# A change to a kernel

A Trainium2 kernel in raw Bass. Each change is traced through the code before it is run; then its result is given, and at the end why.

## The inputs

From the reference program:

~~~python
D_MODEL = 1024
BATCH = 1
SEQ = 512
DEPTH = 1
MEM_LEN = 256
HG_HEADS = 4
HG_DK = 128
HG_DV = 128
HG_WIDTH = HG_HEADS * HG_DV
HG_CHUNK = 64
SG_GROUPS = 4
SG_DIM = 128
SG_WIDTH = SG_GROUPS * SG_DIM
SG_CHUNK = 128
MIX_WIDTH = HG_WIDTH + SG_WIDTH
IN_WIDTH = 4 * HG_WIDTH + 2 * SG_WIDTH
X_HEADS = 4
X_HEAD_DIM = D_MODEL // X_HEADS
D_FF = 2816
ALPHA = (2.0 * DEPTH) ** 0.25
BETA = (8.0 * DEPTH) ** -0.25
LN_EPS = 1e-5
HEAD_DIM = 64
N_Q_HEADS = 8
N_KV_HEADS = 2
Q_PER_KV = N_Q_HEADS // N_KV_HEADS
ATTN_WIDTH = N_Q_HEADS * HEAD_DIM
KV_WIDTH = N_KV_HEADS * HEAD_DIM
ROPE_PAIRS = HEAD_DIM // 4
ROPE_THETA = 10000.0
Q_BLOCK = 128
POOL_WINDOWS = (2, 4, 8, 16)
N_POOL_GROUPS = len(POOL_WINDOWS)
POOL_WIDTH = D_MODEL - ATTN_WIDTH
POOL_GROUP_DIM = POOL_WIDTH // N_POOL_GROUPS
MIX_WIDTH_2 = ATTN_WIDTH + POOL_WIDTH
IN_WIDTH_2 = ATTN_WIDTH + 2 * KV_WIDTH + POOL_WIDTH
D_FF_2 = ((8 * D_MODEL // 3 + 255) // 256) * 256
GRID_W = 64
EPS = 1e-6
def setup_inputs(seed=0):
    out = dict(first_inputs(seed))
    for name, value in second_inputs(seed + 1).items():
        if name != "x":
            out[name + "_2"] = value
    return out
def setup_inputs(seed=0):
    import zlib
    import numpy as np
    out = dict(_drawn_inputs(seed))
    spreads = {}
    factors = {'ln1_b': 4.378,
     'hg_norm_g': 4.742,
     'sg_ln_g': 6.535,
     'sg_ln_b': 8.0,
     'sg_b_s': 4.916,
     'ln2_b': 5.184,
     'mem_ln_g': 8.0,
     'mem_ln_b': 8.0,
     'ln3_b': 5.337,
     'ln4_b': 5.355,
     'q_norm_g_2': 8.0,
     'k_norm_g_2': 8.0,
     'pool_b_2': 5.959,
     'pool_scale_2': 2.829,
     'norm2_g_2': 3.077}
    for name, (base, spread) in spreads.items():
        noise = np.random.default_rng([zlib.crc32(name.encode()), seed]).standard_normal(out[name].shape)
        drawn = base * np.exp(spread * noise) if base else spread * noise
        out[name] = __import__('jax').numpy.asarray(drawn.astype(out[name].dtype))
    for name, factor in factors.items():
        out[name] = (out[name] * factor).astype(out[name].dtype)
    return out
~~~

## The kernel

This version passes the check below. Parts that the changes do not touch are left out, as marked.

~~~python
from contextlib import ExitStack
import numpy as np
import concourse.bass as bass
from concourse import mybir
F32 = mybir.dt.float32
F32R = mybir.dt.float32r
I32 = mybir.dt.int32
ACT = mybir.ActivationFunctionType
ALU = mybir.AluOpType
AX = mybir.AxisListType
P = 128
T = 512
D = 1024
KD = D // P
# ... lines 15 to 19 left out
SG = 4
# ... lines 21 to 30 left out
BANKS = 4
AHEAD = 3
HALF = T // 2
COLS = (slice(0, HALF), slice(HALF, T))
# ... lines 35 to 38 left out
V_POOLB, V_POOLS, V_HGN, V_LB, V_QN, V_KN, V_SGG, V_SGB, V_ROWS = 96, 100, 104, 105, 113, 114, 115, 119, 123
# ... lines 40 to 76 left out
def build(nc, A, out):
    ctx = ExitStack()
    with ctx:
        def sem(name):
            return ctx.enter_context(nc.semaphore(name))
# ... lines 82 to 89 left out
        bank = [ctx.enter_context(nc.psum_tensor(f"bank{i}", [P, T], F32)) for i in range(8)]
# ... lines 91 to 100 left out
        wT = sb("wT", [P, SG, P])
# ... lines 102 to 135 left out
        wsin = take("wsin", [P, SG, P])
# ... lines 137 to 139 left out
        mu = take("mu", [P, SG, T])
        mv = take("mv", [P, SG, T])
# ... lines 142 to 150 left out
        sgb = take("sgb", [P, 2, T])
# ... lines 152 to 156 left out
        shi = take("shi", [P, SG, T], F32R)
        take = region(WORK + 48 * KB)
        slo = take("slo", [P, SG, T], F32R)
# ... lines 160 to 209 left out
        def vcol(row):
            return vecs[:, row:row + 1]
# ... lines 212 to 216 left out
        def add(name, kind, K, n, src, width=P):
# ... lines 218 to 222 left out
        def add_ffn(name, wg, wu, wd):
            t0 = 0
            for part, n in enumerate(PARTS):
                def up(tile, odd, t0=t0):
                    return cols(wu if odd else wg, 0, KD, tile + t0)
                add(f"{name}_up{part}", "up", KD, 2 * n, up)
                add(f"{name}_down{part}", "down", n, KD, lambda j, t0=t0, n=n: cols(wd, t0, n, j))
# ... lines 230 to 233 left out
        add("in", "lin", KD, 24, lambda j: cols(A["w_in"][0], 0, KD, IN_ORDER[j]))
        add("out", "lin", KD, KD, lambda j: cols(A["w_out"][0], 0, KD, j))
        add("mk", "lin", KD, KD, lambda j: cols(A["xa_w_k"][0], 0, KD, j))
        add("mv", "lin", KD, KD, lambda j: A["xa_w_v"][0].rearrange("(k p) f -> p k f", p=P)[
            :, 2 * (j % 4):2 * (j % 4) + 2, j // 4 * T:(j // 4 + 1) * T], T)
        add("xq", "lin", KD, KD, lambda j: cols(A["xa_w_q"][0], 0, KD, j))
        add("xo", "lin", KD, KD, lambda j: cols(A["xa_w_o"][0], 0, KD, j))
        add_ffn("f2", A["ffn2_w_gate"][0], A["ffn2_w_up"][0], A["ffn2_w_down"][0])
        add("in2", "lin", KD, 10, lambda j: cols(A["w_in_2"][0], 0, KD, IN2_ORDER[j]))
        add("out2", "lin", KD, KD, lambda j: cols(A["w_out_2"][0], 0, KD, j))
# ... lines 244 to 254 left out
        block_done = sem("block_done")
        hidden_hi = sem("hidden_hi")
        bank_free = sem("bank_free")
# ... lines 258 to 271 left out
        class NormSignals:
            def __init__(self, s, norms=0, operands=0):
# ... lines 274 to 280 left out
                self.var = Signal(s["variance"], 2 * norms)
# ... lines 282 to 287 left out
        half_sems = {n: sem(f"half_{n}") for n in (
            "first_half_product", "first_half_added", "squares", "sums", "mean", "mean_of_squares", "mean_squared", "variance",
# ... lines 290 to 293 left out
        HALVED = {"ln1": NormSignals(half_sems), "ln3": NormSignals(half_sems, 1, 1), "ln4": NormSignals(half_sems, 2),
# ... lines 295 to 306 left out
            def link(ins):
                n[0] += 1
                ins.then_inc(s, 1)
                eng.wait_ge(s, n[0])
            return link
        POOL, DVE = 0, 1
        DVE_SPLITS = ("out", "mk", "mv", "xq", "xo", "in2", "out2")
# ... lines 314 to 321 left out
        def plain(ph, j):
            return ph.base + j
        def freed(ph, j):
            return plain(ph, j) + 1
# ... lines 326 to 347 left out
        def quarter(p):
            return slice(p * D // 4, (p + 1) * D // 4)
# ... lines 350 to 360 left out
                eng.wait_ge(hi_quarter, 2 * p + b + 1)
            else:
                eng.wait_ge(hi_ready, b + 1)
        def split_quarter_lo(eng, b, p):
            wait_quarter_hi(eng, b, p)
            eng.tensor_tensor(wlo[:, b, quarter(p)], wraw[:, b, quarter(p)], whi[:, b, quarter(p)],
                              ALU.subtract).then_inc(lo_quarter[b] if p < 3 else LO[b][0], 1)
        def wait_quarter_lo(eng, b, p):
            if p < 3:
                eng.wait_ge(lo_quarter[b], p + 1)
            else:
                eng.wait_ge(*LO[b])
        def act_weights(eng, b):
            if b >= len(blocks):
                return
            split_hi(eng, b)
        def pool_weights(eng, b):
            if b >= len(blocks):
                return
            if lo_owner(b) == POOL:
                split_lo(eng, b)
        def dve_weights(eng, b):
            if b >= len(blocks):
                return
# ... lines 385 to 394 stand in the diff
        def multiply(eng, ph, j, xhi, xlo, width=T):
            b = ph.base + j
            o = bank_of(ph, j)[:, 0:width]
            eng.wait_ge(hi_ready, b + 1)
            wait_bank(eng, ph, j)
            for k in range(ph.K):
                w = whi[:, b % 4, k * P:(k + 1) * P]
                eng.matmul(o, w, xhi[:, k, :], start=(k == 0), stop=False)
                eng.matmul(o, w, xlo[:, k, :], start=False, stop=False)
            eng.wait_ge(*LO[b])
            for k in range(ph.K):
                mm = eng.matmul(o, wlo[:, b % RAW, k * P:(k + 1) * P], xhi[:, k, :],
                                start=False, stop=(k == ph.K - 1))
            mm.then_inc(block_done, 1)
        def multiply_two(eng, ph, xhi, xlo, width, ready, order=None):
            eng.wait_ge(hi_ready, ph.base + 2)
            for j in range(2):
                wait_bank(eng, ph, j)
                eng.wait_ge(*LO[ph.base + j])
            for n, k in enumerate(order or range(ph.K)):
                hi = HI_OF.get(ph.name.split("_")[0])
                if hi is None:
                    eng.wait_ge(*ready(n))
                else:
# ... lines 419 to 450 left out
        def wait_block(eng, ph, j):
            eng.wait_ge(block_done, plain(ph, j) + 1)
        NORMS = {"ln1": (True, V_LN1G, V_LN1B), "ln2": (True, V_LN2G, V_LN2B),
                 "ln3": (True, V_LN3G, V_LN3B), "ln4": (True, V_LN4G, V_LN4B),
# ... lines 455 to 458 left out
        HALF_MEAN = {norm: (4, 6) for norm in ("ln1", "ln3", "ln4")}
        HALF_SQ = {"ln1": (5, 7), "ln3": (5, 7), "ln4": (5, 7), "rms1": (bank_number(phases["in2"], 2), 4), "rms2": (5, 7)}
# ... lines 461 to 489 left out
            for name, makers in MAKERS.items():
                for i, m in enumerate(makers):
                    n[m] += 1
                    if name == layer and i == k:
                        return (act_pool, act_dve)[m], n[m]
        def by(layer, k):
            return MAKERS[layer][k]
        HI_OF = {"out": 0, "xq": 8}
        SUM_STEPS = KD - 1
        s_ident = sem("identity_loaded")
        s_x = [sem(f"x_loaded{i}") for i in range(4)]
        s_mem, s_const, s_vec, s_ws, s_rows = (sem(n) for n in
                                                    ("mem_loaded", "consts_loaded", "vectors_loaded",
                                                     "spatial_loaded", "rows_loaded"))
        s_masks = sem("masks_loaded")
        s_fT = sem("scores_turned")
        s_fold = sem("scores_turned_taken")
        s_xT = sem("x_transposed")
        s_xhi = sem("x_hi")
        s_xres = sem("x_residual")
        s_vT0 = sem("vectors_transposed")
        s_vecs = sem("vectors_ready")
        s_lbe = sem("bound_exps")
        s_wsT = sem("spatial_transposed")
# ... lines 514 to 519 stand in the diff
        s_fg = sem("forget_ready")
        s_lf = sem("log_forget")
        s_cum = sem("cum_ready")
        s_ivT = sem("values_transposed")
        s_ivc = sem("values_copied")
        s_arg = sem("decay_args")
        s_dexp = sem("decays")
        s_qk = sem("scaled_qk")
        s_smm = sem("score_products")
        s_put = sem("scores_put")
        s_az = sem("scores_zeroed")
        s_ebd = sem("exp_cum")
        s_kd = sem("key_decay_args")
        s_kde = sem("key_decays")
        s_ke = sem("end_keys")
        s_keT = sem("end_keys_transposed")
        s_kec = sem("end_keys_copied")
        s_um = sem("state_products")
        s_st = sem("states_ready")
        s_om = sem("outputs_product")
        s_osq = sem("outputs_squared")
        s_oss = sem("outputs_square_sum")
        s_ors = sem("outputs_rstd")
        s_on = sem("outputs_normed")
# ... lines 544 to 570 left out
        s_kxh = sem("memory_keys_hi")
# ... lines 572 to 595 left out
        IN_ORDER = ([FZ0 + h for h in range(HG)] + [Q0, IV0, Q0 + 1, IV0 + 1, V0, V0 + 1, V0 + 2, Q0 + 2, IV0 + 2,
                                                    Q0 + 3, IV0 + 3, V0 + 3]
                    + [U0 + g for g in range(SG)] + [G0 + h for h in range(HG)])
# ... lines 599 to 627 left out
        for g, (at, b) in enumerate(((11, 6), (15, 6), (19, 6), (21, 4))):
            if g == SG - 1:
# ... lines 630 to 651 left out
        def in_dst(c):
# ... lines 653 to 655 left out
            return split({IV0: ivt[:, n % 2, :], G0: mg[:, n, :], U0: mu[:, n % SG, :], V0: mv[:, n % SG, :]}[group])
# ... lines 657 to 699 left out
        def rows_of(h):
            return slice(HD * (h % 2), HD * (h % 2) + HD), slice(HD * (1 - h % 2), HD * (1 - h % 2) + HD)
# ... lines 702 to 706 left out
        def _(sp):
# ... lines 708 to 711 left out
            for part in range(4):
                at = slice(part * D // 4, (part + 1) * D // 4)
# ... lines 714 to 726 left out
            vec_rows(V_SGG, A["sg_ln_g"][0], SG)
            vec_rows(V_SGB, A["sg_ln_b"][0], SG)
# ... lines 729 to 749 left out
            sp.dma_start(sgb[:, 0, :], A["sg_b_s"].rearrange("o g c -> o (g c)").broadcast_to([P, T])).then_inc(s_rows, 16)
# ... lines 751 to 758 left out
            for name in ("mk", "mv", "xq", "xo"):
# ... lines 760 to 787 left out
        def _(act):
# ... lines 789 to 802 left out
            def square_tile(ph, norm, j, h=None):
                s, at = HALVED[norm], slice(0, T) if h is None else COLS[h]
                if h == 0:
                    act.wait_ge(*s.added.at(j - 3))
                else:
                    act.wait_ge(bank_free, freed(ph, j))
                if j >= 2:
                    act.wait_ge(*s.sums.at(sum_number(j - 2, h or 0)))
                act.activation(square[:, j % 2, at], res[:, j, at], ACT.Square).then_inc(s.squares.sem, 1)
            def mean_square(norm, h):
                act.wait_ge(*HALVED[norm].mean.at(h + 1))
                act.activation(var[:, 0, COLS[h]], mean_half(norm, h), ACT.Square).then_inc(HALVED[norm].mean_sq.sem, 1)
            def rstd_half(norm, h):
# ... lines 816 to 823 left out
                act.activation(square_half_mean(norm, h), rstd[:, at], ACT.Exp, scale=-0.5).then_inc(s.rstd.sem, 1)
            def affine(norm, h, k):
                s, at = HALVED[norm], COLS[h]
                g, b = vcol(NORMS[norm][1] + k), vcol(NORMS[norm][2] + k)
                act.wait_ge(*s.scaled.at(8 * h + k + 1))
                if norm != "ln4":
                    act.activation(ahi[:, k, at], res[:, k, at], ACT.Identity, bias=b, scale=g).then_inc(s.hi.sem, 1)
                act.activation(res[:, k, at], res[:, k, at], ACT.Identity, bias=b, scale=g).then_inc(s.normed.sem, 1)
            def square_normed(h, k):
# ... lines 833 to 835 left out
                act.wait_ge(*HALVED["ln4"].normed.at(8 * h + k + 1))
# ... lines 837 to 841 left out
            def tail(ph, norm):
                for j in range(4):
                    hi_stream(ph, j)
                    square_tile(ph, norm, j)
                hi_stream(ph, 4)
                for j in range(4, KD):
                    square_tile(ph, norm, j, 0)
                square_tile(ph, norm, 4, 1)
            def layer_norm_halves(ph, nx, norm):
                tail(ph, norm)
                mean_square(norm, 0)
# ... lines 853 to 856 left out
                square_tile(ph, norm, 5, 1)
# ... lines 858 to 860 left out
                square_tile(ph, norm, 6, 1)
                affine(norm, 0, 4)
                square_tile(ph, norm, 7, 1)
# ... lines 864 to 867 left out
                mean_square(norm, 1)
# ... lines 869 to 872 left out
            def scale_norm_halves(ph, nx, norm):
                tail(ph, norm)
                rstd_half(norm, 0)
                hi_stream(ph, 5)
                cast(norm, 0, 0)
                cast(norm, 0, 1)
                square_tile(ph, norm, 5, 1)
                hi_stream(ph, 6)
                cast(norm, 0, 2)
                cast(norm, 0, 3)
                square_tile(ph, norm, 6, 1)
                hi_stream(ph, 7)
                cast(norm, 0, 4)
                square_tile(ph, norm, 7, 1)
                for k in range(5, KD):
                    cast(norm, 0, k)
                hi_stream(nx, 0)
                rstd_half(norm, 1)
                for k in range(KD):
                    cast(norm, 1, k)
            def two_norms_halves(ph, nx):
                tail(ph, "ln4")
                mean_square("ln4", 0)
                hi_stream(ph, 5)
                rstd_half("ln4", 0)
                for k in range(KD):
# ... lines 899 to 918 stand in the diff
                    square_normed(1, k)
                    if k == 1:
                        hi_stream(nx, 0)
                rstd_half("rms1", 1)
                for k in range(KD):
                    cast("rms1", 1, k)
            def use_logs():
                act.preload_act_table_set("natural_log_exp_and_others")
            def second_norm(m):
                if m == 2:
                    act.wait_ge(stat_mean, 1)
                    act.activation(var[:, 0, :], mean_of("ln2"), ACT.Square).then_inc(mean_sq, 1)
                    act.wait_ge(var_ready, 1)
                    link(act.activation(rstd[:, :], var[:, 1, :], ACT.Ln, bias=small[:, S_EPS5:S_EPS5 + 1]))
                    act.activation(square_mean_of("ln2"), rstd[:, :], ACT.Exp, scale=-0.5).then_inc(rstd_ready, 1)
                if m - 1 in LN2_AT:
                    k = LN2_AT[m - 1]
                    act.wait_ge(scaled, k + 1)
                    g, b = vcol(V_LN2G + k), vcol(V_LN2B + k)
                    act.activation(ahi[:, k, :], res[:, k, :], ACT.Identity, bias=b, scale=g).then_inc(hi_act, 1)
                    act.activation(res[:, k, :], res[:, k, :], ACT.Identity, bias=b, scale=g).then_inc(normed, 1)
            def ffn(name, last, once=None):
                for part in range(len(PARTS)):
                    ph = phases[f"{name}_up{part}"]
# ... lines 943 to 971 left out
            def mixer(kind, n):
                if kind == "forget":
# ... lines 974 to 976 left out
                    act.activation(keys(n), split(at), ACT.Sigmoid, scale=-1.0).then_inc(bank_free, 1)
# ... lines 978 to 999 left out
                elif kind == "normed":
                    act.wait_ge(s_oss, n + 1)
                    link(act.activation(ors[:, :], bank[7][:, :], ACT.Ln, bias=small[:, S_EPS5:S_EPS5 + 1]))
                    act.activation(ors[:, :], ors[:, :], ACT.Exp, scale=-0.5).then_inc(s_ors, 1)
                elif kind == "gelu":
                    wait_in(act, V0 + n if n < SG else U0 + n - SG)
                    x = mv[:, n, :] if n < SG else mu[:, n - SG, :]
# ... lines 1007 to 1009 left out
                elif kind == "centre":
                    act.wait_ge(s_sgv, n + 1)
                    link(act.activation(sgr[:, :], sgmv[:, :, 1], ACT.Ln, bias=small[:, S_EPS5:S_EPS5 + 1]))
                    act.activation(sgr[:, :], sgr[:, :], ACT.Exp, scale=-0.5).then_inc(s_sgr, 1)
                elif kind == "silu":
                    wait_in(act, G0 + n)
                    act.activation(mg[:, n, :], mg[:, n, :], ACT.Silu).then_inc(s_act2, 1)
            def operand_hi(first, last):
                for k in OUT_TILES[first:last]:
                    wait_mixed(act, k)
                    act.copy(split(out_hi(k)), mixed(k)).then_inc(hi_act, 1)
            act.preload_act_table_set("sigmoid_and_others")
            for n, tasks in enumerate(plan):
                if 1 <= n <= 2:
                    hi_stream(phases["in"], n)
                if n >= 22:
                    hi_stream(phases["in"], n - 1)
                if n == 23:
                    operand_hi(0, EARLY)
                for task in tasks:
                    mixer(*task)
                if 2 < n < 21:
                    hi_stream(phases["in"], n)
                if n >= 4:
                    if IN_ORDER[n] in (IV0 + 2, IV0 + 3):
# ... lines 1035 to 1040 stand in the diff
                    act.copy(accT[:, :], bank[7][:, 0:HALF]).then_inc(s_fold, 1)
            hi_stream(phases["in"], 23)
            operand_hi(EARLY, 5)
            mixer("silu", 3)
            operand_hi(5, KD)
            use_logs()
            for j in range(KD):
                hi_stream(phases["out"], j)
                square_res(j, phases["out"])
                if j == MEM_AT:
                    act.wait_ge(s_mv, 1)
                    link(act.activation(mrs[:, :], mmv[:, :, 1], ACT.Ln, bias=small[:, S_EPS5:S_EPS5 + 1]))
                    act.activation(mrs[:, :], mrs[:, :], ACT.Exp, scale=-0.5).then_inc(s_mr, 1)
                if j == MEM_AT + 1:
                    for k in range(KD):
                        act.wait_ge(s_ma, k + 1)
                        act.copy(mhi[:, k, :], mval[:, k % MVAL, :]).then_inc(s_mh, 1)
            def key_hi(j):
                wait_block(act, phases["mk"], j)
                act.activation(kxhi[:, j, :], bank_of(phases["mk"], j)[:, 0:MEM], ACT.Identity, scale=(D // XH) ** -0.5).then_inc(s_kxh, 1)
            def query_hi(j):
                wait_block(act, phases["xq"], j)
                act.copy(qxhi[:, j, :], bank_of(phases["xq"], j)[:, :]).then_inc(s_qxh, 1)
            def value_hi(half):
                wait_block(act, phases["mv"], 4 * half + 3)
                for m in range(MT):
                    act.copy(vxhi[:, m, half * T:(half + 1) * T], bank[2 * half + m][:, :]).then_inc(s_vxh, 1)
            for m in range(2 * KD):
                if 1 <= m <= KD:
                    key_hi(m - 1)
                hi_stream(phases["mk"], m)
# ... lines 1072 to 1124 left out
            def prepare(kind, j):
# ... lines 1126 to 1128 left out
                elif kind == "rstd":
                    act.wait_ge(s_hss, j + 1)
                    link(act.activation(r2[:, j % 2, :], bank[4 + j % 2][:, :], ACT.Ln, bias=small[:, S_EPS6:S_EPS6 + 1]))
                    act.activation(r2[:, j % 2, :], r2[:, j % 2, :], ACT.Exp, scale=-0.5).then_inc(s_hrs, 1)
                elif kind == "stack":
                    act.wait_ge(s_hr, j + 1)
                    for n in range(2):
                        own = slice(HD * n, HD * n + HD)
# ... lines 1137 to 1154 left out
            def invert_sums(h):
# ... lines 1156 to 1160 left out
                act.activation(rinv[own, h % 2, :], rinv[other, h % 2, :], ACT.Exp, scale=-1.0).then_inc(s_si, 1)
# ... lines 1162 to 1187 left out
        def _(pool):
# ... lines 1189 to 1197 left out
            def tail(ph, nx, norm):
                for j in range(6):
                    lo_stream(ph, j)
                if norm == "rms1":
                    lo_stream(ph, 6)
                    for k in range(KD):
                        if SQUARED_BY[0][k] == POOL:
                            pool.wait_ge(*HALVED["ln4"].normed.at(k + 1))
                            pool.tensor_tensor(squares[:, k, COLS[0]], res[:, k, COLS[0]], res[:, k, COLS[0]], ALU.mult).then_inc(squared_pool, 1)
# ... lines 1207 to 1271 left out
            for name in ("mk", "mv", "xq"):
# ... lines 1273 to 1278 left out
            for n, g in enumerate(POOL_ORDER):
# ... lines 1280 to 1284 left out
                for lv in range(g + 1):
# ... lines 1286 to 1290 left out
                    link(pool.tensor_tensor(dst[:, lo:lo + wide], src[:, a0:a0 + wide], src[:, a1:a1 + wide], ALU.add))
                    src = dst
                pool.wait_ge(s_rcn[n % 2], 16 * (n // 2 + 1))
                link(pool.tensor_tensor(src[:, 8:8 + T], src[:, 8:8 + T], rcnt[:, n % 2, :], ALU.mult))
# ... lines 1295 to 1298 left out
        def _(dve):
# ... lines 1300 to 1307 left out
            def hidden(ph, j, t0, scale):
# ... lines 1309 to 1313 left out
                dve.scalar_tensor_tensor(out=hval[:, tile % 2, :], in0=gate[:, tile % 2, :], scalar=scale,
                                         in1=bank_of(ph, j)[:, :], op0=ALU.mult, op1=ALU.mult).then_inc(value_done, 1)
# ... lines 1316 to 1318 left out
            def add_res(ph, j, scale):
                wait_block(dve, ph, j)
                dve.scalar_tensor_tensor(out=res[:, j, :], in0=res[:, j, :], scalar=scale,
                                         in1=bank_of(ph, j)[:, :], op0=ALU.mult, op1=ALU.add).then_inc(bank_free, 1)
            def add_sums(j):
# ... lines 1324 to 1329 left out
                dve.tensor_tensor(sum1[:, :], last[0], res[:, j, :], ALU.add)
                dve.tensor_tensor(sum2[:, :], last[1], square[:, j % 2, :], ALU.add).then_inc(sums_done, 1)
            def second_norm(m):
# ... lines 1333 to 1340 left out
                if m in LN2_AT:
# ... lines 1342 to 1344 left out
                    dve.tensor_tensor(res[:, k, :], res[:, k, :], square_mean_of("ln2"), ALU.mult).then_inc(scaled, 1)
# ... lines 1346 to 1349 left out
            def add_half(ph, norm, j, h, scale):
# ... lines 1351 to 1355 left out
                i = dve.scalar_tensor_tensor(out=res[:, j, at], in0=res[:, j, at], scalar=scale,
                                             in1=bank_of(ph, j)[:, at], op0=ALU.mult, op1=ALU.add)
# ... lines 1358 to 1361 left out
            def sum_tile(norm, j, h=None):
                s, at = HALVED[norm], slice(0, T) if h is None else COLS[h]
# ... lines 1364 to 1367 left out
                if NORMS[norm][0]:
                    dve.tensor_tensor(sum1[:, at], last[0], res[:, j, at], ALU.add)
                dve.tensor_tensor(sum2[:, at], last[1], square[:, j % 2, at], ALU.add).then_inc(s.sums.sem, 1)
            def variance(norm, h):
                s, at = HALVED[norm], COLS[h]
                dve.wait_ge(*s.sq.at(h + 1))
                dve.wait_ge(*s.mean_sq.at(h + 1))
                both = square_half_mean(norm, h)
                link(dve.tensor_tensor(both, both, var[:, 0, at], ALU.subtract))
                dve.tensor_scalar(var[:, 1, at], both, 0.0, None, ALU.max).then_inc(s.var.sem, 1)
# ... lines 1378 to 1380 left out
            def scale_tile(norm, h, k):
                s, at = HALVED[norm], COLS[h]
                dve.wait_ge(*s.rstd.at(h + 1))
                dve.tensor_tensor(res[:, k, at], res[:, k, at], square_half_mean(norm, h), ALU.mult).then_inc(s.scaled.sem, 1)
            def standardise(norm, h, k):
                centre(norm, h, k)
                scale_tile(norm, h, k)
            def rescale(norm, h, k):
                s, at = HALVED[norm], COLS[h]
                dve.wait_ge(*s.rstd.at(h + 1))
                if norm == "rms1":
                    dve.wait_ge(*HALVED["ln4"].normed.at(8 * h + k + 1))
                if k >= 4:
                    dve.wait_ge(*low_half(norm, h, k - 4))
                dve.scalar_tensor_tensor(out=scaled_tile(k)[:, at], in0=res[:, k, at], scalar=vcol(NORMS[norm][1] + k),
                                         in1=square_half_mean(norm, h), op0=ALU.mult, op1=ALU.mult).then_inc(s.scaled.sem, 1)
# ... lines 1397 to 1419 left out
            def layer_norm_halves(ph, nx, norm, alpha):
                tail(ph, norm, alpha)
                variance(norm, 0)
# ... lines 1423 to 1428 left out
                standardise(norm, 0, 2)
                low(norm, 0, 0)
                sum_tile(norm, 5, 1)
                standardise(norm, 0, 3)
                standardise(norm, 0, 4)
# ... lines 1434 to 1436 left out
                standardise(norm, 0, 5)
                sum_tile(norm, 6, 1)
                standardise(norm, 0, 6)
                add_half(ph, norm, 7, 1, alpha)
                standardise(norm, 0, 7)
# ... lines 1442 to 1444 left out
                variance(norm, 1)
# ... lines 1446 to 1449 left out
                for k in range(2, KD):
                    standardise(norm, 1, k)
# ... lines 1452 to 1466 left out
                lo_stream(ph, 7)
                rescale(norm, 0, 4)
                sum_tile(norm, 6, 1)
                rescale(norm, 0, 5)
                low(norm, 0, 4)
                add_half(ph, norm, 7, 1, alpha)
                rescale(norm, 0, 6)
                rescale(norm, 0, 7)
                low(norm, 0, 6)
                lo_stream(nx, 0)
                for k in range(KD):
                    rescale(norm, 1, k)
                    if k:
                        low(norm, 1, k - 1)
                low(norm, 1, KD - 1)
            def two_norms_halves(ph, nx, alpha):
                tail(ph, "ln4", alpha)
                variance("ln4", 0)
                centre("ln4", 0, 0)
                centre("ln4", 0, 1)
                scale_tile("ln4", 0, 0)
                scale_tile("ln4", 0, 1)
                add_half(ph, "ln4", 5, 1, alpha)
# ... lines 1490 to 1507 stand in the diff
                    if SQUARED_BY[1][k] == DVE:
                        dve.wait_ge(*HALVED["ln4"].normed.at(8 + k + 1))
                        dve.tensor_tensor(squares[:, k, COLS[1]], res[:, k, COLS[1]], res[:, k, COLS[1]], ALU.mult).then_inc(squared_dve, 1)
                for k in range(KD):
                    rescale("rms1", 1, k)
                    if k >= 1:
                        low("rms1", 1, k - 1)
            def ffn(name, alpha, scale, last, once=None):
                for part in range(len(PARTS)):
                    ph = phases[f"{name}_up{part}"]
                    t0 = part_tile0(ph.name)
                    for j in range(ph.n):
                        if j % 2:
                            hidden(ph, j, t0, scale)
                        if j or ph.base == 0 or part:
                            lo_stream(ph, j)
                    if once and part == 0:
                        once()
                    ph = phases[f"{name}_down{part}"]
                    if last and part == len(PARTS) - 1:
                        last(ph)
                        return
                    for j in range(KD):
# ... lines 1531 to 1552 left out
            def vectors():
                dve.wait_ge(s_vT0, 1)
                link(dve.tensor_copy(vecs[:, 0:V_ROWS], bank[4][:, 0:V_ROWS]))
                link(dve.tensor_scalar(vcol(V_QN), vcol(V_QN), HD ** -0.5, None, ALU.mult))
# ... lines 1557 to 1562 left out
                dve.copy_predicated(wT[:, :, :], cmask[:, :, :].broadcast_to([P, SG, P]),
                                    bank[5][:, :].rearrange("p (g t) -> p g t", g=SG)).then_inc(s_wTr, 1)
                dve.wait_ge(s_lbe, 1)
                link(dve.tensor_tensor(small[:, S_OML:S_OML + 4], small[:, S_E0:S_E0 + 4], small[:, S_E1:S_E1 + 4], ALU.add))
                link(dve.reciprocal(small[:, S_OML:S_OML + 4], small[:, S_OML:S_OML + 4]))
                link(dve.tensor_tensor(small[:, S_LB:S_LB + 4], small[:, S_E0:S_E0 + 4], small[:, S_OML:S_OML + 4], ALU.mult))
                link(dve.tensor_scalar(small[:, S_OML:S_OML + 4], small[:, S_LB:S_LB + 4], -1.0, 1.0, ALU.mult, ALU.add))
            ffn("f1", ALPHA, 0.5, lambda ph: layer_norm_halves(ph, phases["in"], "ln1", 1.0), vectors)
            def level_scale(s):
# ... lines 1572 to 1578 left out
                dve.tensor_tensor(halves(level_w[:, e % 2, :], lv), runs(k, 0, HALF + c, c), runs(d, 0, HALF + c, c), ALU.mult)
                dve.tensor_tensor(halves(level_x[:, e % 2, :], lv), runs(q, c, 3 * HALF - c, c), runs(d, c, HALF - c, c),
                                  ALU.mult).then_inc(s_qk, 1)
# ... lines 1582 to 1597 left out
            def mixer(kind, n):
                if kind == "forget":
                    lb, oml = small[:, S_LB + n:S_LB + n + 1], small[:, S_OML + n:S_OML + n + 1]
                    dve.wait_ge(bank_free, freed(phases["in"], n))
                    link(dve.tensor_scalar(cum[:, n, :], cum[:, n, :], oml, lb, ALU.mult, ALU.add))
                    link(dve.tensor_scalar(cum[:, n, :], cum[:, n, :], 2.0 ** -60, None, ALU.max))
                    dve.tensor_scalar(keys(n), keys(n), oml, None, ALU.mult).then_inc(s_fg, 1)
                elif kind == "scan":
                    dve.wait_ge(s_masks, 48)
                    dve.wait_ge(s_lf, n + 1)
                    dve.tensor_tensor_scan(cum[:, n, :], restart[:, :], cum[:, n, :], 0.0, ALU.mult, ALU.add).then_inc(s_cum, 1)
# ... lines 1609 to 1617 left out
                elif kind == "ends":
# ... lines 1619 to 1625 left out
                    link(dve.tensor_tensor(split(qe[:, :]), queries(n), split(eb[:, :]), ALU.mult))
                    dve.wait_ge(s_kde, n + 1)
                    dve.tensor_tensor(kend[:, 0:HALF], kend[:, 0:HALF], mqk[:, n, 0, 1, :], ALU.mult)
                    dve.tensor_tensor(kend[:, HALF:], kend[:, HALF:], chunk(n, 1, 2), ALU.mult).then_inc(s_ke, 1)
# ... lines 1630 to 1632 left out
                elif kind == "states":
                    dve.wait_ge(s_um, n + 1)
                    link(dve.tensor_copy(state[:, 0, :], bank[7][:, 0:P]))
                    for j in range(1, 3):
                        i = dve.scalar_tensor_tensor(out=state[:, j, :], in0=state[:, j - 1, :],
                                                     scalar=eb[:, (j + 1) * P - 1:(j + 1) * P],
                                                     in1=bank[7][:, j * P:(j + 1) * P], op0=ALU.mult, op1=ALU.add)
# ... lines 1640 to 1642 left out
                elif kind == "normed":
                    dve.wait_ge(s_ors, n + 1)
                    dve.scalar_tensor_tensor(out=queries(n), in0=split(bank[6][:, :]), scalar=vcol(V_HGN), in1=split(ors[:, :]),
                                             op0=ALU.mult, op1=ALU.mult).then_inc(s_on, 1)
                elif kind == "gate":
                    dve.wait_ge(s_act2, n + 1)
                    dve.wait_ge(s_on, n + 1)
                    dve.tensor_tensor(queries(n), queries(n), split(mg[:, n, :]), ALU.mult).then_inc(s_prod, 1)
                elif kind == "centre":
                    pb_ = bank[SPATIAL_BANK[n]]
                    dve.wait_ge(s_gvT, n + 1)
                    for t in range(TT):
                        link(dve.bn_stats(sgst[:, t, :], pb_[:, t * P:(t + 1) * P]))
                    for t in range(TT):
                        i = dve.bn_aggr(sgmv[:, t, :], sgst[:, t, :])
                        if t < TT - 1:
                            link(i)
                    i.then_inc(s_sgv, 1)
                    if n == SG - 1:
                        for g in range(EARLY):
                            mixer("spatial", g)
                    dve.wait_ge(s_sgr, n + 1)
                    for t in range(TT):
                        i = dve.tensor_scalar(vn[:, n, t * P:(t + 1) * P], pb_[:, t * P:(t + 1) * P],
                                              sgmv[:, t, 0:1], sgr[:, t:t + 1], ALU.subtract, ALU.mult)
                    i.then_inc(s_vn, 1)
                elif kind == "bias":
                    dve.wait_ge(s_sm, n + 1)
                    dve.scalar_tensor_tensor(out=mv[:, n, :].rearrange("p (n f) -> p n f", f=P),
                                             in0=bank[MIX_BANK[n]][:, :].rearrange("p (n f) -> p n f", f=P), scalar=vcol(V_SGG + n),
# ... lines 1673 to 1684 stand in the diff
                    dve.tensor_tensor(mu[:, n, :], mu[:, n, :], mv[:, n, :], ALU.mult).then_inc(s_mul, 1)
            GATES = {2: (("forget", 0),), 3: (("forget", 1),), 4: (("forget", 2), ("scan", 0), ("forget", 3))}
            def operand_lo(n):
                k = OUT_TILES[n]
                dve.wait_ge(hi_act, n + 1)
                dve.tensor_tensor(split(out_lo(k)), mixed(k), split(out_hi(k)), ALU.subtract).then_inc(act_dve, 1)
            for n, tasks in enumerate(plan):
                for task in GATES.get(n, ()):
                    mixer(*task)
                if n >= 9 and n % 4 == 1:
                    mixer("states", (n - 9) // 4)
                if n == 23:
                    lo_stream(phases["in"], 22)
                    operand_lo(1)
                for task in tasks:
                    if task[0] not in ("forget", "log"):
                        mixer(*task)
                if 5 <= n < 8:
                    mixer("scan", n - 4)
                if 0 < n < 22:
                    lo_stream(phases["in"], n)
            mixer("bias", 3)
            operand_lo(3)
            mixer("spatial", 3)
# ... lines 1709 to 1712 left out
            for j in range(KD):
# ... lines 1714 to 1724 left out
                if j == MEM_AT:
                    dve.wait_ge(s_mr, 1)
                    for t in range(MT):
                        dve.tensor_scalar(memin[:, t, :], memin[:, t, :], mmv[:, t, 0:1], mrs[:, t:t + 1],
                                          ALU.subtract, ALU.mult).then_inc(s_mn, 1)
                if j == MEM_AT + 1:
                    for k in range(KD):
# ... lines 1732 to 1734 left out
                        dve.tensor_scalar(mval[:, k % MVAL, :], bank[4 + k // 2][:, (k % 2) * MEM:(k % 2 + 1) * MEM],
                                          vcol(V_MEMG + k), vcol(V_MEMB + k), ALU.mult, ALU.add).then_inc(s_ma, 1)
            add_sums(KD - 1)
            for j in range(KD):
                dve.wait_ge(s_kxh, j + 1)
                dve.scalar_tensor_tensor(out=kxlo[:, j, :], in0=bank_of(phases["mk"], j)[:, 0:MEM], scalar=(D // XH) ** -0.5,
                                         in1=kxhi[:, j, :], op0=ALU.mult, op1=ALU.subtract).then_inc(bank_free, 1)
                lo_stream(phases["mk"], j)
                second_norm(j)
            def value_lo(half):
                at = slice(half * T, (half + 1) * T)
# ... lines 1746 to 1749 left out
            for j in range(KD):
                lo_stream(phases["mv"], j)
# ... lines 1752 to 1766 left out
            def cross_normalise(h):
                for t in range(TT):
# ... lines 1769 to 1771 left out
                    dve.tensor_scalar(px[:, h % 2, t, :], px[:, h % 2, t, :], small[:, S_RI + c:S_RI + c + 1], None,
                                      ALU.mult).then_inc(s_pn, 1)
# ... lines 1774 to 1810 left out
            def prepare(kind, j):
# ... lines 1812 to 1816 left out
                if kind == "rstd":
                    dve.wait_ge(s_hrs, j + 1)
                    dve.scalar_tensor_tensor(out=x, in0=x, scalar=vcol(V_QN if j else V_KN), in1=r2[:, j % 2, :],
                                             op0=ALU.mult, op1=ALU.mult).then_inc(s_hn, 1)
                elif kind == "rope":
# ... lines 1822 to 1825 left out
                    link(dve.tensor_tensor(r3[:, :], bank[6 + j % 2][:, :], rope[:, 1, :], ALU.mult))
                    link(dve.tensor_tensor(x, x, rope[:, 0, :], ALU.mult))
                    dve.tensor_tensor(x, x, r3[:, :], ALU.add).then_inc(s_hr, 1)
# ... lines 1829 to 1835 left out
                elif kind == "stack":
                    for n in range(2):
                        own, other = slice(HD * n, HD * n + HD), slice(HD * (1 - n), HD * (1 - n) + HD)
# ... lines 1839 to 1857 left out
            def divide(h):
                own, other = rows_of(h)
                dve.wait_ge(s_si, h + 1)
                dve.tensor_tensor(ao[own, (h // 2) % 2, :], bank[6 + h % 2][own, :], rinv[own, h % 2, :], ALU.mult).then_inc(s_pn, 1)
# ... lines 1862 to 1866 left out
            for h in range(QH):
# ... lines 1868 to 1874 left out
                if 0 <= h - POOL_AT - 1 < 4:
# ... lines 1876 to 1880 left out
                    dve.tensor_scalar(po[:, n % 2, :], bank[5][:, :], vcol(V_POOLB + g), vcol(V_POOLS + g),
                                      ALU.add, ALU.mult).then_inc(s_py, 1)
# ... lines 1883 to 1895 left out
        def _(pe):
# ... lines 1897 to 1910 left out
            def half_stats(ph, norm, h):
                s, at, last = HALVED[norm], COLS[h], KD - 1
                pe.wait_ge(*s.sums.at(sum_number(last - h, h)))
                if NORMS[norm][0]:
                    i = pe.matmul(mean_half(norm, h), mats[:, C_MEAN, :], sum1[:, at], start=True, stop=(h == 0))
                    if h:
                        pe.wait_ge(bank_free, freed(ph, last))
                        i = pe.matmul(mean_half(norm, h), mats[:, C_MEAN, :], res[:, last, at], start=False, stop=True)
                    i.then_inc(s.mean.sem, 1)
                i = pe.matmul(square_half_mean(norm, h), mats[:, C_MEAN, :], sum2[:, at], start=True, stop=(h == 0))
                if h:
                    pe.wait_ge(*s.squares.at(square_number(last, h)))
                    i = pe.matmul(square_half_mean(norm, h), mats[:, C_MEAN, :], square[:, last % 2, at], start=False, stop=True)
                i.then_inc(s.sq.sem, 1)
# ... lines 1925 to 1937 left out
            def tail(ph, norm, xhi, xlo):
# ... lines 1939 to 1942 left out
                for j in range(4, KD):
                    pe.wait_ge(*s.added.at(j - 3))
                    multiply_half(ph, j, 1, xhi, xlo).then_inc(block_done, 1)
                    if j == 4:
                        half_stats(ph, norm, 0)
# ... lines 1948 to 1966 left out
                        if h and k == KD - 1:
                            mm.then_inc(block_done, 1)
            STATS_AT = 3
            def head(nx, norm, between, middle=None):
                pair_half(nx, norm, 0, between)
                wait_bank(pe, nx, 2)
                multiply_half(nx, 2, 0, ahi, alo)
                if middle:
                    middle()
                wait_bank(pe, nx, 3)
                multiply_half(nx, 3, 0, ahi, alo)
                pair_half(nx, norm, 1)
                for j in range(2, 4):
                    multiply_half(nx, j, 1, ahi, alo).then_inc(block_done, 1)
            def one_norm(ph, nx, norm, xhi, xlo):
                tail(ph, norm, xhi, xlo)
                head(nx, norm, lambda k: half_stats(ph, norm, 1) if k == STATS_AT else None)
            def add_square(h, k):
                s, at = HALVED["rms1"], COLS[h]
                pe.wait_ge(*squared(h, k))
                i = pe.matmul(square_half_mean("rms1", h), mats[:, C_MEAN, :], squares[:, k, at], start=(k == 0), stop=(k == KD - 1))
                if k == KD - 1:
                    i.then_inc(s.sq.sem, 1)
# ... lines 1990 to 2000 stand in the diff
                head(nx, "rms1", None, squares)
            def ffn(name, last, once=None):
                for part in range(len(PARTS)):
                    ph = phases[f"{name}_up{part}"]
                    if ph.base == 0:
                        first_blocks(ph)
                    for j in range(0 if part else 2 if ph.base == 0 else 4, ph.n):
                        multiply(pe, ph, j, ahi, alo)
                    if once and part == 0:
                        once()
                    ph = phases[f"{name}_down{part}"]
                    t0 = part_tile0(ph.name)
                    multiply_hidden(pe, ph, t0)
                    if last and part == len(PARTS) - 1:
                        for j in range(2, 4):
                            multiply(pe, ph, j, hhi, hlo)
                        last(ph)
                        return
                    for j in range(1, KD):
                        if j >= 2:
                            multiply(pe, ph, j, hhi, hlo)
                        if part == len(PARTS) - 1 and j >= 1:
                            store_tile(ph, j - 1)
# ... lines 2024 to 2042 left out
            def turn_vectors():
# ... lines 2044 to 2047 left out
                for g in range(SG):
# ... lines 2049 to 2084 left out
            def level_product(s):
# ... lines 2086 to 2088 left out
                if n < len(LEVELS):
                    e = NTH[s]
                    pe.wait_ge(s_qk, e + 1)
                    for j in range(TT // 2):
                        at = slice(j * P, (j + 1) * P)
# ... lines 2094 to 2099 left out
            def mixer(kind, n):
# ... lines 2101 to 2148 left out
                elif kind == "turn":
# ... lines 2150 to 2154 left out
                    four(bank[SPATIAL_BANK[n]], mv[:, n, :], s_gvT)
                elif kind == "row_sums":
                    pe.wait_ge(s_wTr, 1)
                    pe.matmul(bank[6][:, :], mats[:, C_M128, :], wT[:, :, :].rearrange("p g t -> p (g t)"), start=True, stop=True).then_inc(s_ws1, 1)
# ... lines 2159 to 2186 left out
            linear("mk", lambda k: (s_ml, k + 1), mhi, mlo, MEM, after=stats_ln2)
            def multiply_values():
                ph = phases["mv"]
                for j in range(KD):
                    b, half = ph.base + j, j // 4
                    pe.wait_ge(hi_ready, b + 1)
                    if j % 4 == 0:
                        pe.wait_ge(bank_free, freed(phases["mk"], 4 + 2 * half + 1))
                    for n in range(2):
                        k, w = 2 * (j % 4) + n, whi[:, b % 4, n * T:(n + 1) * T]
                        for m in range(MT):
                            o, at = bank[2 * half + m][:, :], slice(m * P, (m + 1) * P)
# ... lines 2199 to 2207 left out
            def cross_scores(h):
# ... lines 2209 to 2214 left out
                for t in range(TT):
                    o, at = bank[SCORE_BANK[h] + t // 2][:, (t % 2) * MEM:(t % 2 + 1) * MEM], slice(t * P, (t + 1) * P)
# ... lines 2217 to 2230 left out
            def cross_attend(h):
                pe.wait_ge(s_pcd, 2 * h + 2)
                if h == 0:
                    pe.wait_ge(bank_free, freed(phases["mv"], KD - 1))
# ... lines 2235 to 2238 left out
                for d in range(2):
                    o, at = bank[ATTEND_BANK[h] + d][:, :], slice((2 * h + d) * P, (2 * h + d + 1) * P)
# ... lines 2241 to 2367 left out
~~~

## The check

Each version is built for the chip and then run in the instruction-level simulator with its race detector on. The run must end, and the outputs must be finite and agree with the reference within bounds. A version can fail by a data race, a semaphore race, a deadlock, NaN or inf, wrong values, a read of memory that it has not written, or a refusal by the build. The simulator fills memory that was never written with NaN and refuses most reads of bytes that still belong to an earlier tile.

## Change 1, to the kernel above

~~~diff
--- before.py
+++ after.py
@@ -385,10 +385,10 @@
             if lo_owner(b) == DVE:
                 split_lo(eng, b)
         def bank_number(ph, j):
-            return plain(ph, j % 2 if ph.name == "in" and j >= 4 else j) % BANKS
+            return plain(ph, j % 2 if ph.name == "in" and j >= 4 else j + 2 if ph.name in ("out", "mk") else j) % BANKS
         def wait_bank(eng, ph, j):
             last = plain(ph, j) - BANKS
-            if ph.name == "in" and j >= 6 or ph.name == "out" and j < 2:
+            if ph.name == "in" and j >= 6 or ph.name == "mv" and j < 2:
                 last = plain(ph, j - 2)
             if last >= 0:
                 eng.wait_ge(bank_free, last + 1)
@@ -514,6 +514,7 @@
         s_wTz = sem("spatial_zeroed")
         s_wTr = sem("spatial_ready")
         s_ws1 = sem("spatial_row_sums")
+        s_offset = sem("spatial_offset_scaled")
         s_out = sem("out_stored")
         s_oT = sem("out_transposed")
         s_ob = sem("out_copied")
@@ -899,20 +900,18 @@
                     if k == 2:
                         square_tile(ph, "ln4", 5, 1)
                         hi_stream(ph, 6)
-                    if k == 4:
-                        square_tile(ph, "ln4", 6, 1)
-                    if k == 5:
-                        square_tile(ph, "ln4", 7, 1)
-                    if k == 7:
-                        mean_square("ln4", 1)
                     affine("ln4", 0, k)
                     square_normed(0, k)
+                square_tile(ph, "ln4", 6, 1)
+                square_tile(ph, "ln4", 7, 1)
                 rstd_half("rms1", 0)
                 for k in range(KD):
                     cast("rms1", 0, k)
+                    if k == 1:
+                        mean_square("ln4", 1)
                     if k == 3:
                         hi_stream(ph, 7)
-                    if k == 4:
+                    if k == 5:
                         rstd_half("ln4", 1)
                 for k in range(KD):
                     affine("ln4", 1, k)
@@ -1035,6 +1034,11 @@
                         act.wait_ge(s_ivT, IN_ORDER[n] - IV0 - 1)
                     wait_block(act, phases["in"], n)
                     act.copy(in_dst(IN_ORDER[n]), split(bank_of(phases["in"], n)[:, :])).then_inc(bank_free, 1)
+                if n == 6:
+                    act.wait_ge(s_ws1, 1)
+                    for g in range(SG):
+                        at = slice(g * P, (g + 1) * P)
+                        act.activation(sgb[:, 1, at], bank[6][:, at], ACT.Copy, scale=vcol(V_SGB + g)).then_inc(s_offset, 1)
                 if n >= 9 and n % 4 == 1:
                     h = (n - 9) // 4
                     act.wait_ge(s_fT, h + 1)
@@ -1490,18 +1494,17 @@
                 standardise("ln4", 0, 2)
                 sum_tile("ln4", 5, 1)
                 standardise("ln4", 0, 3)
-                standardise("ln4", 0, 4)
+                for k in range(4, KD):
+                    standardise("ln4", 0, k)
                 add_half(ph, "ln4", 6, 1, alpha)
-                standardise("ln4", 0, 5)
                 sum_tile("ln4", 6, 1)
-                standardise("ln4", 0, 6)
                 add_half(ph, "ln4", 7, 1, alpha)
-                standardise("ln4", 0, 7)
-                variance("ln4", 1)
                 for k in range(KD):
                     rescale("rms1", 0, k)
                     if k >= 1:
                         low("rms1", 0, k - 1)
+                    if k == 3:
+                        variance("ln4", 1)
                 for k in range(KD):
                     standardise("ln4", 1, k)
                 for k in range(KD):
@@ -1673,12 +1676,10 @@
                                              in1=sgb[:, 1:2, n * P:(n + 1) * P].broadcast_to([P, TT, P]),
                                              op0=ALU.mult, op1=ALU.add).then_inc(s_so, 1)
                 elif kind == "offset":
-                    dve.wait_ge(s_ws1, 1)
-                    for g in range(SG):
-                        at = slice(g * P, (g + 1) * P)
-                        link(dve.tensor_scalar(sgb[:, 1, at], bank[6][:, at], vcol(V_SGB + g), float(P), ALU.mult, ALU.mult))
                     dve.wait_ge(s_rows, 16)
-                    link(dve.tensor_tensor(sgb[:, 1, :], sgb[:, 1, :], sgb[:, 0, :], ALU.add))
+                    dve.wait_ge(s_offset, SG)
+                    link(dve.scalar_tensor_tensor(out=sgb[:, 1, :], in0=sgb[:, 1, :], scalar=float(P), in1=sgb[:, 0, :],
+                                                  op0=ALU.mult, op1=ALU.add))
                 elif kind == "spatial":
                     dve.wait_ge(s_gv, 4 + n + 1)
                     dve.wait_ge(s_so, n + 1)
@@ -1990,11 +1991,10 @@
             def two_norms(ph, nx):
                 tail(ph, "ln4", hhi, hlo)
                 for k in range(KD):
-                    if k == STATS_AT:
-                        half_stats(ph, "ln4", 1)
                     if k == 0:
                         pe.wait_ge(bank_free, freed(ph, KD - 2))
                     add_square(0, k)
+                half_stats(ph, "ln4", 1)
                 def squares():
                     for k in range(KD):
                         add_square(1, k)
~~~

### Trace

1. The diff in order.
- `bank_number`: "out" and "mk" blocks rotate by two over banks 0..3.
- `wait_bank`: the j-2 exception moves from `"out"`, j<2 to `"mv"`, j<2 (semaphore `bank_free`).
- New semaphore `s_offset`.
- ACT `two_norms_halves`: `square_tile` 6 and 7 (half 1), `mean_square("ln4", 1)` and `rstd_half("ln4", 1)` come later.
- ACT "in" loop at n == 6: four Copy activations read bank 6 and write `sgb[:, 1, at]`.
- DVE `two_norms_halves`: the order of `add_half`, `sum_tile` and `standardise` changes, and `variance("ln4", 1)` moves to k == 3 of the rescale loop.
- DVE "offset": four scales are removed and one fused multiply-add is added.
- PE `two_norms`: `half_stats(ph, "ln4", 1)` runs after all of `add_square(0, k)`.

2. Phase alignment. The f1 phases add 2n per up and 8 per down. Over 2816/128 = 22 tiles this is 44 plus a multiple of 8, and a base of 0 mod 4 follows for "in". "in" adds 24, and "out", "mk", "mv" and "xq" add 8 each, so all these bases are 0 mod 4.

3. "out" banks. j = 0,1,2,3 now take banks 2,3,0,1. `wait_bank(out, 0)` gives last = in 20 and `wait_bank(out, 1)` gives in 21. For out 2 and 3, in banks 0 and 1, last = in 22 and in 23. "in" j=22,23 use `j % 2`, so banks 0 and 1, and these waits match. out 4..7 take banks 2,3,0,1 and wait for out 0..3, the true previous holders. Are banks 2 and 3 free of mixer data when out 0 and 1 start? The values of `MIX_BANK` and `SPATIAL_BANK`, and the PE mixer tasks, are left out or only partly printed, so this stays undecided and does not count as a finding.

4. "mk" banks. mk 0..3 take 2,3,0,1, and last = out 4..7 in banks 2,3,0,1. These match. mk 4..7 take 2,3,0,1, behind mk 0..3. So at the end mk 4 is in bank 2, mk 5 in bank 3, mk 6 in bank 0 and mk 7 in bank 1.

5. "mv" banks. PE does not place these by `bank_number`: `multiply_values` uses `bank[2 * half + m][:, :]`. Half 0 (j 0..3) writes banks 0 and 1; half 1 writes banks 2 and 3. The printed wait is `pe.wait_ge(bank_free, freed(phases["mk"], 4 + 2 * half + 1))`. For half 0 it is freed(mk, 5), which is mk.base+6; for half 1 it is freed(mk, 7), which is mk.base+8. In the old map mk 4,5 were in banks 0,1 and mk 6,7 in banks 2,3, so both waits covered the right holders. In the new map half 0 writes the banks of mk 6 and mk 7 after waiting only for mk 5.

6. Does another edge hold the PE back? Readers of mk 6 and 7: ACT `key_hi(j)` reads `bank_of(phases["mk"], j)[:, 0:MEM]` after `wait_block`, and DVE reads the same columns in the kxlo `scalar_tensor_tensor` with `.then_inc(bank_free, 1)` after `s_kxh >= j + 1`. For mk 7 that is bank 1, columns 0..255. The first mv block has n in 0..1 and m over the MT memory tiles (256/128 = 2), so it writes bank 0 and then bank 1, all 512 columns.
The other printed wait is `pe.wait_ge(hi_ready, b + 1)`. ACT's loop issues `key_hi(m - 1)` and then `hi_stream(phases["mk"], m)`. With `AHEAD = 3`, mv block 0 (mk.base + 8) would be split at m = 5, before `key_hi(6)` and `key_hi(7)`. Even in the least favourable reading, where the split comes at m = 8, only ACT's reads would be ordered. DVE's subtraction for mk 7 increments `bank_free` to mk.base+8, and nothing that half 0 waits for before its first write includes it.

7. Could `LO` supply the edge? In `multiply` the low product waits `LO[b]` only after the high products. In DVE's loop `lo_stream(phases["mk"], j)` follows the kxlo of j. For half 0 to be held until kxlo 7, the first mv matmul would have to wait for a lo block made at j = 7 or later. The wlo depth `RAW` and the body of `lo_stream` are not printed, and neither are the matmul lines 2199 to 2207, but the explicit bank gate is printed above them and names mk 5. The printed head of `multiply_values` has no lo wait beside its `hi_ready` wait at the top. The `wait_bank` exception for `"mv"`, j < 2 names mk 6 and 7, the right holders, but the printed head of `multiply_values` calls no `wait_bank`. That edit protects nothing in the lines shown.

8. Concrete trip. PE finishes mk 7 and increments `block_done`. DVE has freed mk 5, so `bank_free` is mk.base+6. PE passes the gate and writes bank 0 and then bank 1, while ACT and DVE have yet to read mk 7 in bank 1 and possibly mk 6 in bank 0. The Trainium skill's PSUM page states that TensorE writing and ScalarE or VectorE reading one bank and quadrant at once is a collision, and that the guard must be by bank. This write-after-read has no edge; kxlo and kxhi could also be wrong.

9. Half 1 writes banks 2 and 3 after mk 7 is freed. `bank_free` increments in DVE order, so mk 4 and 5 are covered. xq j 0..3 use banks 0..3; their waits on mv are partly unprinted, and mv's bank order is unchanged.

10. Spatial offset. ACT waits `s_ws1 >= 1`, then reads bank 6 and writes `sgb[:, 1, at]` four times, so `s_offset` reaches 4. DVE waits `s_offset >= SG = 4`, and the DMA row by `s_rows >= 16`. The arithmetic is ws·b·128 + row, as before. A per-partition scale is an allowed ACTIVATE operand. Later writers of bank 6 that wait for `s_so` are also behind ACT's reads, because DVE's bias follows the offset. `vcol` was written in `vectors()`, and ACT used other columns of `vecs` in the ln1 affine. This closes.

11. ln4 order as a possible cycle. ACT's square 6 needs DVE add 6, which needs standardise up to 7 (half 0) and only the rstd of half 0. ACT squares 7 after DVE add 7. PE's `add_square(0, 7)` needs affine/square 7 of half 0, issued before. PE's half 1 stats need sum 6 and square 7, both issued before rms1 waits. ACT's `mean_square` at k = 1 needs rescale 0 and 1, then PE. DVE's `variance` at k = 3 needs that, and low 2 needs cast 2, after `mean_square`. ACT's `rstd_half("ln4", 1)` at k = 5 needs the variance, and casts 4 and 5 need rescales 4 and 5, which follow it. No cycle appears. Square numbering keeps the order 5, 6, 7.

12. Weighing. The offset and ln4 changes hold as printed. The certain gap is half 0 of `multiply_values`, which waits for mk 5 while its banks 0 and 1 now hold mk 6 and 7. An unproved earlier risk is banks 2 and 3 at the start of "out", which would be the same kind of fault. The forecast is a data race on PSUM banks 0 and 1 between PE's mv writes and the key reads.

Verdict before the run: it fails with a data race (chance of passing: 8 in 100).

### Result

The version failed with a data race.

~~~text
PsumBankConflict: PSUM bank conflict (core 0): PE WRITE(bank0) and the earlier Activation READ(bank0) both use PSUM bank 0, partitions 0-31, and nothing orders them: the earlier instruction is Activation instruction #345 and engine PE is only synchronized with Activation instructions through #341.
Prior Instruction I-1621 : ACT Activation wait:S[block_done]>=107 out=[dt.float32r@kxhi_106_set+1536:[[2048, 128], [1, 256]]] in=[dt.float32@bank0_set:[[512, 128], [1, 256]], 0, 0.0625, 0] func=ActivationFunctionType.Identity  update:S[memory_keys_hi]++1
Current Instruction I-9870 :  PE Matmult wait:S[bank_free]>=106 out=[dt.float32@bank0_set:[[512, 128], [1, 512]]] in=[dt.float32r@whi_55_set:[[4096, 128], [1, 512]], dt.float32r@mhi_103_set:[[2048, 128], [1, 128]]] start_tensor_calc=True stop_tensor_calc=False tile_size=(128, 128) tile_position=(0, 0) 
~~~

## Trying a fix

Step 5 found it. `block_done` 107 minus 7 puts the mk base at 100; `kxhi` offset 1536 is tile 6, in bank 0. `bank_free` 106 covers only mk 5. Half 0 needs mk 7 freed; half 1, already covered by mk 5, can share that wait.

~~~diff
--- before.py
+++ after.py
@@ -2192,5 +2192,5 @@
                     pe.wait_ge(hi_ready, b + 1)
                     if j % 4 == 0:
-                        pe.wait_ge(bank_free, freed(phases["mk"], 4 + 2 * half + 1))
+                        pe.wait_ge(bank_free, freed(phases["mk"], KD - 1))
                     for n in range(2):
                         k, w = 2 * (j % 4) + n, whi[:, b % 4, n * T:(n + 1) * T]
~~~

Count 108 follows DVE's last `kxlo` read, which follows `key_hi(7)` through `s_kxh`, so both readers of banks 0 and 1 precede mv. PE finished mk 7 earlier, and neither engine's printed path to those reads needs an mv product, so a deadlock is unlikely. The out phase was passed without a report. The reordered ln4 half remains unexercised; a hidden fault there is the main risk. Chance of passing: 88 in 100.

The patched version passed the check.

The pass confirms that half 0's wait for mk 7 orders the key reads before the mv writes, and that no second fault stands behind it in the simulator; the patched version was not run on a chip. The patch cures the fault and keeps the whole change. Half 0 gives up the chance to start while mk 6 and 7 are still being read, which the new banks require. Half 1's wait now adds nothing to half 0's.

## Why change 1 failed

The deciding rule is in the Trainium skill's PSUM page: accesses by two engines to one bank and quadrant must be ordered. Before the change mk 4 and 5 held banks 0 and 1, so half 0's wait for mk 5 was right. By that page an overlap on a chip raises `PSUM_COLLISION` and mostly gives the reader wrong data, and a write that lands before the key reads gives wrong keys.

The trace in hindsight. The forecast before the run of the change was right. Steps 5 and 6 decided it and hold: the banks of `multiply_values` set against the gate on mk 5. Step 8 put mk 7 first and mk 6 as "possibly"; the message names mk 6. Step 6's split at m = 5 and step 7's dismissal of a `LO` edge rested on unprinted bodies and lines; the message confirms the missing ACT order. Step 3's doubt about banks 2 and 3 at the start of "out" is settled for the simulator, because the patched version keeps that mapping and passes. It also keeps the edits of steps 10 and 11, and the exception for "mv" in `wait_bank`, which has no caller in the printed lines of `multiply_values`.

To carry over. When a phase's block-to-bank mapping is rotated, list every consumer that names banks or predecessor blocks by hand, here `multiply_values` with its literal `4 + 2 * half + 1`, and recompute which block last held each bank.
